# A change to a kernel

A Trainium2 kernel in raw Bass. Each change is traced through the code before it is run; then its result is given, and at the end why.

## The inputs

From the reference program:

~~~python
D_MODEL = 1024
BATCH = 1
SEQ = 128
DEPTH = 1
DEC_BATCH = 1
DEC_SEQ = 256
PAST_LEN = 128
GRID_W = 64
EPS = 1e-6
GLA_HEADS = 4
GLA_DK = 64
GLA_DV = 128
GLA_GATE_RANK = 16
GLA_GATE_NORM = 16.0
GLA_CHUNK = 32
GLA_KEY_W = GLA_HEADS * GLA_DK
GLA_VAL_W = GLA_HEADS * GLA_DV
MLA_HEADS = 4
Q_LORA = 256
KV_LORA = 128
NOPE_DIM = 64
ROPE_DIM = 32
V_DIM = 128
QK_DIM = NOPE_DIM + ROPE_DIM
MLA_OUT_W = MLA_HEADS * V_DIM
ROPE_THETA = 10000.0
ATTN_BLOCK = 128
MIX_W = GLA_VAL_W + MLA_OUT_W
IN_WIDTHS = (GLA_KEY_W, GLA_KEY_W, GLA_VAL_W, GLA_VAL_W, GLA_GATE_RANK, GLA_GATE_RANK, Q_LORA, KV_LORA, ROPE_DIM)
D_IN = sum(IN_WIDTHS)
N_EXPERTS = 64
TOP_K = 8
N_GROUPS = 8
TOPK_GROUPS = 4
D_EXPERT = 256
ROUTED_SCALE = 2.5
MOE_BLOCK = 128
kernel_name = 'hybrid_gla_mla_moe_diffusion_step'
~~~

The reference program's inputs, by name, type and shape:

~~~text
x_prompt: float32 [1, 128, 1024]
x_sample: float32 [1, 256, 1024]
c: float32 [1, 1024]
state_gla_fwd: float32 [1, 1, 4, 64, 128]
state_gla_bwd: float32 [1, 1, 4, 64, 128]
cache_mla_ckv: float32 [1, 1, 128, 128]
cache_mla_krope: float32 [1, 1, 128, 32]
c_ctx: float32 [1024]
w_ada: float32 [1, 1024, 6144]
b_ada: float32 [1, 6144]
g_norm1: float32 [1, 1024]
g_norm2: float32 [1, 1024]
w_in: float32 [1, 1024, 1984]
w_gk_fwd: float32 [1, 16, 256]
b_gk_fwd: float32 [1, 256]
w_gk_bwd: float32 [1, 16, 256]
b_gk_bwd: float32 [1, 256]
g_gla_out: float32 [1, 128]
g_q_lora: float32 [1, 256]
w_uq: float32 [1, 256, 384]
g_kv_lora: float32 [1, 128]
w_ukv: float32 [1, 128, 768]
g_qk_q: float32 [1, 96]
g_qk_k: float32 [1, 96]
w_out: float32 [1, 1024, 1024]
w_router: float32 [1, 1024, 64]
b_router: float32 [1, 64]
w_exp_gate: float32 [1, 64, 1024, 256]
w_exp_up: float32 [1, 64, 1024, 256]
w_exp_down: float32 [1, 64, 256, 1024]
w_sh_gate: float32 [1, 1024, 256]
w_sh_up: float32 [1, 1024, 256]
w_sh_down: float32 [1, 256, 1024]
~~~

## The kernel

This version passes the check below. Parts that the changes do not touch are left out, as marked.

~~~python
from contextlib import ExitStack
import numpy as np
import concourse.bass as bass
from concourse import mybir
F32 = mybir.dt.float32
F32R = mybir.dt.float32r
BF16 = mybir.dt.bfloat16
I32 = mybir.dt.int32
ALU = mybir.AluOpType
ACT = mybir.ActivationFunctionType
AX = mybir.AxisListType
P = 128
D = 1024
NC = D // P
NT = 3
# ... lines 16 to 18 left out
MH, NOPE, ROPE, VD = 4, 64, 32, 128
QK = NOPE + ROPE
# ... lines 21 to 40 left out
def shape_constants():
    i = np.arange(P)
    ident = np.eye(P, dtype=np.float32)
    before = (i[:, None] <= i[None, :]).astype(np.float32)
    after = (i[:, None] >= i[None, :]).astype(np.float32)
# ... lines 46 to 52 left out
    c = np.stack([cos, cos], 2).reshape(2, P, ROPE).transpose(1, 0, 2).reshape(P, 2 * ROPE)
    s = np.stack([-sin, sin], 2).reshape(2, P, ROPE).transpose(1, 0, 2).reshape(P, 2 * ROPE)
    spread = np.arange(PAIR) % 4 * 8 + np.arange(PAIR) // 4 % 8
    slot = np.broadcast_to(spread.astype(np.float32), (P, PAIR))
    earlier = np.broadcast_to((np.arange(NG)[None, :] < np.arange(NG)[:, None]).reshape(1, NG * NG), (P, NG * NG))
    over = np.broadcast_to(np.arange(NOVER).astype(np.float32), (P, NOVER))
    percol = np.arange(P)[:, None]
    last = 2 * NE * TOK
    key = -np.arange(NE).astype(np.float32)
    key[list(PINNED)] = -last * np.arange(1, len(PINNED) + 1)
    minus = np.broadcast_to(key, (P, NE))
# ... lines 64 to 69 left out
    rankof = np.broadcast_to(ranks.reshape(1, -1), (P, QMAIN))
    turned = np.array([0, 2, 1, 0])[None, :]
    within = np.where(wide, turned, quarter % 2).reshape(1, -1)
    qoff = np.broadcast_to(QTR * np.concatenate([within, (np.arange(QOVER) % 2)[None]], 1), (P, QMAIN + QOVER))
# ... lines 74 to 78 left out
    return np.ascontiguousarray(np.concatenate(
# ... lines 80 to 95 left out
for _n, _w in (("g_gla_out", GDV), ("g_q_lora", QL), ("g_kv_lora", KL), ("g_qk_q", QK), ("g_qk_k", QK), ("b_router", NE)):
# ... lines 97 to 103 left out
def build(nc, A, O):
    ctx = ExitStack()
    with ctx:
        base = (nc.sbuf_base + 63) // 64 * 64
        def at(name, off, shape, dt=F32):
            return nc.alloc_sbuf_tensor_at(name, shape, dt, offset=base + int(off * KB))
        def sem(name):
            return ctx.enter_context(nc.semaphore(name))
        keep = at("keep", 0, [P, KEEP_W])
        small = at("small", 2.5, [P, 600])
        x_sb = at("x_sb", 10, [P, NT, D])
# ... lines 115 to 122 left out
        mixed = at("mixed", 34, [P, NT, D])
        mla = at("mla", 46, [P, NT, QL + KL + ROPE])
        val = at("val", 50.875, [P, 4, MH, VD])
        key = at("key", 58.875, [P, 4, MH, QK])
        qry = at("qry", 64.875, [P, NT, MH, QK])
        keyT = at("keyT", 69.375, [QK, MH, 4 * P])
        qryT = at("qryT", 77.375, [QK, MH, TOK])
# ... lines 130 to 138 left out
        w_out = at("w_out", 124, [P, NC, D])
        decay_p = at("decay_p", 94, [P, 4, TOK])
        decay_m = at("decay_m", 100, [P, 4, TOK])
        kend = at("kend", 106, [P, 4, 2, P])
        kendT = at("kendT", 110, [P, 4, 2, P])
        attn = at("attn", 114, [P, 2, 2, 2, P])
        state0 = at("state0", 118, [P, 2, 2, GDV])
        state1 = at("state1", 120, [P, 4, 2, GDV])
        ada1 = at("ada1", 156, [P, NC, 2, 512])
# ... lines 148 to 162 stand in the diff
        TCW, o = {}, 0
        for n, (_, w) in CW.items():
            if n not in KEEP + LATE:
                TCW[n] = (o, w)
                o += w
        def tc(n):
            return tconst[:, TCW[n][0]:TCW[n][0] + TCW[n][1]]
        def row(n):
            return rows[:, RW[n][0]:RW[n][0] + RW[n][1]]
        small_used = [0]
        def sm(*shape):
            n = int(np.prod(shape))
            a = small[:, small_used[0]:small_used[0] + n]
            small_used[0] += n
            if len(shape) == 2:
                a = a.rearrange("p (a b) -> p a b", b=shape[1])
            if len(shape) == 3:
                a = a.rearrange("p (a b c) -> p a b c", b=shape[1], c=shape[2])
            return a
        ccol = cols[:, 0:16].rearrange("p (s c) -> p s c", s=2)
        g1col = cols[:, 16:24]
# ... lines 184 to 189 stand in the diff
        r1 = sm(NT)
        t1 = sm(NT)
        modc = sm(2 * NC, 2)
        scale1 = sm(NC, 2)
        wgk = at("wgk", 6.5, [P, P])
        lrT = at("lrT", 7.5, [P, TOK])
        lrM = at("lrM", 4.875, [P, NT, 4, 32])
        ss2, v2, r2, t2 = sm(2, NT), sm(2, NT), sm(2, NT), sm(2, NT)
        ssk, vk, rk, tk = sm(4, MH), sm(4, MH), sm(4, MH), sm(4, MH)
        ssq, vq, rq, tq = sm(NT, MH), sm(NT, MH), sm(NT, MH), sm(NT, MH)
        sso, vo, ro, to = sm(NT, MH), sm(NT, MH), sm(NT, MH), sm(NT, MH)
        nmax, psum_p, rden = sm(NT, MH), sm(NT, MH), sm(NT, MH)
        gsm = sm(3, 12)
        gex = sm(3, 12)
        gtot = sm(2, NT)
        gqs = at("gqs", 9.0, [P, QK])
        ps = ctx.enter_context(nc.psum_tensor("ps", [P, 8, 512], F32))
        names = ("consts_in x_in cols_in w_mla_in w_qk_in w_v_in w_g_in w_u_in cache_in state_in brow_in bank0_zero modrow_zero "
                 "w_out_in silu_ready mod1_sb modT_done xn_ready h_ready xT_done xT_sb proj_done proj_sb "
# ... lines 209 to 218 stand in the diff
        xtmp = at("xtmp", 118, [P, D])
        w_router = at("w_router", 122, [P, NC, NE])
        x1 = at("x1", 46, [P, NT, D])
        sq3 = at("sq3", 186, [P, D])
        h2 = at("h2", 34, [P, NT, D])
        h2T = at("h2T", 62, [P, NC, TOK])
        xg = at("xg", 10, [P, 2, D])
        slot_row = at("slot_row", 9, [P, 2], I32)
        w_shgu = at("w_shgu", 94, [P, 2, NC, DE])
        w_shd = at("w_shd", 174, [P, 2, D])
# ... lines 229 to 231 left out
        acc = at("acc", 34, [P, NT, D])
# ... lines 233 to 239 left out
        raw_dn = [[at(f"raw_dn{k}{j}", ((110, 156), (164, 26))[k][j], [P, 2, D]) for j in range(2)] for k in range(2)]
        yhigh = at("yhigh", 124, [P, 2, D], F32R)
        ylow = at("ylow", 132, [P, 2, D], F32R)
        xs = at("xs", 62, [P, NC, PAIR])
        ys = at("ys", 70, [P, 2, D], F32R)
        yscaled = at("yscaled", 70, [P, 2, D])
# ... lines 246 to 258 left out
        gt2 = at("gt2", 18, [P, 2, D])
        h2_dram = nc.dram_tensor("h2_spill", [TOK, D], F32, kind="Internal").ap()
        mod_dram = nc.dram_tensor("mod_spill", [4, 2, D], F32, kind="Internal").ap()
# ... lines 262 to 286 left out
        slots = sm(4)
        gtok, gslot = slots[:, 0:2], slots[:, 2:4]
        next_slots = sm(4)
        gtmp = sm(2, 2 * QPU)
# ... lines 291 to 293 left out
        ss3, v3, r3, t3 = sm(NT), sm(NT), sm(NT), sm(NT)
        ssa, va = sm(1), sm(1)
        names2 = ("x1_in w_router_in shgu_in shd_in late_in x1_ready sq_done h2_ready "
# ... lines 297 to 299 left out
                 "turned ast_ready y_done yh_done yl_done scat_done acc_done").split()
        S.update({n: sem(n) for n in names2})
        xg_in = [sem(f"xg_in{k}") for k in range(2)]
        gu_in = [sem(f"gu_in{k}") for k in range(2)]
        dn_in = [sem(f"dn_in{k}") for k in range(2)]
        block = ctx.enter_context(nc.Block())
        lat = [(0, 0), (1, 1), (1, 2)]
        misc = (["lrT"] + [f"z{k}" for k in range(4)] + ["ckvT", "cqT0", "cqT1"]
# ... lines 308 to 312 left out
                + ["pos", "key", "tabR", "tabP", "tabG", "tabJ", "tabK", "start"])
# ... lines 314 to 318 left out
            freed_no[n] = freed_all
        proj = ([f"mla{t}" for t in range(NT)] + [f"qk{k}" for k in range(4)] + [f"v{t}" for t in range(NT)]
                + ["g0", "g1", "s0"] + [f"s1{h}" for h in range(MH)] + ["g2"] + [f"s2{h}" for h in range(MH)])
        proj_no = {n: k for k, n in enumerate(proj)}
        wo = [f"wo{t}{n}" for t in range(NT) for n in range(2)] + [f"sg{t}" for t in range(NT)]
        wo_no = {n: k for k, n in enumerate(wo)}
# ... lines 325 to 331 stand in the diff
            return ps[:, proj_no[n] % 4, 0:w]
        def wbank(n):
            return ps[:, (4, 2, 3)[wo_no[n] % 3], :]
        def hbank(n, w=512):
            return ps[:, hr_no[n] % 2, 0:w]
        combos = [(0, 0), (1, 0), (0, 1), (1, 2)]
# ... lines 338 to 342 left out
        def rbank(n):
            return ps[:, 4 + rest_no[n] % 4, :]
# ... lines 345 to 348 left out
        def _(sp):
            def load(dst, src, s, n=16):
                sp.dma_start(dst, src).then_inc(S[s], n)
            load(keep[:, 0:P], A["c_keep"][:, 0:P], "consts_in")
            load(x_sb[:, 0, :], A["x_prompt"][0], "x_in")
            load(x_sb[:, 1:3, :], A["x_sample"][0].rearrange("(t p) d -> p t d", p=P), "x_in")
            load(cols[:, 0:44], A["c_cols"], "cols_in")
            w_ada = rows_pc(A["w_ada"][0], 6 * D)
            w_in = A["w_in"][0].rearrange("(c p) n -> p c n", p=P)
            low, high = slice(0, NC // 2), slice(NC // 2, NC)
            for h in range(2):
                for c in range(NC):
                    if h:
                        sp.wait_ge(S["ada1_used"], c + 1)
                    cols_ = w_ada[:, c, 0:2 * D].rearrange("p (j n) -> p j n", j=2)[:, :, h * 512:(h + 1) * 512]
                    sp.dma_start(ada1[:, c], cols_).then_inc(ada1_in[c], 16)
                if not h:
                    load(w_mla[:, low], w_in[:, low, 1536:1984], "w_mla_in")
            load(w_qk[:, low], w_in[:, low, 0:512], "w_qk_in")
            load(w_mla[:, high], w_in[:, high, 1536:1984], "w_mla2_in")
            load(w_qk[:, high], w_in[:, high, 0:512], "w_qk2_in")
            load(tconst[:], A["c_trunk"], "consts_in")
            load(keep[:, P:], A["c_keep"][:, P:], "consts_in")
            load(rows[:], A["c_rows"].partition_broadcast(P), "consts_in")
            load(wgk[:], A["c_wgk"], "consts_in")
            load(krope[:, 3, :], A["cache_mla_krope"][0, 0], "cache_in")
            load(ckvn[:, 3, :], A["cache_mla_ckv"][0, 0], "cache_in")
            load(w_v[:], w_in[:, :, 512:1024], "w_v_in")
            load(w_g[:], w_in[:, :, 1024:1536], "w_g_in")
# ... lines 378 to 395 stand in the diff
                    sp.wait_ge(S["proj_done"], proj_no["qk3"] + 1)
                    load(state0[:, 0], A["state_gla_fwd"][0, 0].rearrange("(b h) k v -> (h k) b v", h=2), "state_in")
                    load(state0[:, 1], A["state_gla_bwd"][0, 0].rearrange("(b h) k v -> (h k) b v", h=2), "state_in")
                    sp.wait_ge(S["ckv_ready"], 1)
# ... lines 400 to 409 stand in the diff
            load(x1[:, 0, :], A["x_prompt"][0], "x10_in")
            sp.wait_ge(S["mod_out"], 16 * 8)
            for s in range(2):
                load(gt1[:, s], mod_dram[0, s:s + 1].partition_broadcast(P), "gt1_in")
            for s in range(2):
                load(add2[:, s], mod_dram[1, s:s + 1].partition_broadcast(P), "nm_in")
                load(mul2[s][:], mod_dram[2, s:s + 1].partition_broadcast(P), "nm_in")
# ... lines 417 to 420 left out
            sp.dma_start(x1[:, 1:3, :], A["x_sample"][0].rearrange("(t p) d -> p t d", p=P)).then_inc(S["x1_in"], 16)
            sp.wait_ge(S["misc_done"], misc_no["o2"] + 1)
            sp.wait_ge(S["out_done"], 64)
            sp.dma_start(w_router[:], rows_pc(A["w_router"][0], NE)).then_inc(S["w_router_in"], 16)
# ... lines 425 to 430 left out
            def gate_up_of(e):
                return A["c_gate_up"][e].rearrange("p (c n) -> p c n", c=NC)
            def down_of(e):
                return A["w_exp_down"][0, e].rearrange("(p c) n -> p c n", c=2)
# ... lines 435 to 437 left out
            sp.dma_start(w_shgu[:, 0], rows_pc(A["w_sh_gate"][0], DE)).then_inc(S["shgu_in"], 16)
            sp.dma_start(w_shgu[:, 1], rows_pc(A["w_sh_up"][0], DE)).then_inc(S["shgu_in"], 16)
            sp.dma_start(late[:], A["c_late"]).then_inc(S["late_in"], 16)
            sp.dma_start(raw_dn[0][0][:], down_of(PINNED[0])).then_inc(dn_in[0], 16)
            for t in range(NT):
# ... lines 443 to 448 left out
                if t == 0:
                    for s in range(2):
                        sp.dma_start(gt2[:, s], mod_dram[3, s:s + 1].partition_broadcast(P)).then_inc(S["gt2_in"], 16)
            sp.dma_start(w_shd[:], A["w_sh_down"][0].rearrange("(p c) n -> p c n", c=2)).then_inc(S["shd_in"], 16)
# ... lines 453 to 480 left out
            for k, (n, t) in enumerate(last_order):
                sp.wait_ge(S["y_ready"], k + 1)
                dst = O["y_prompt"][0] if t == 0 else O["y_sample"][0, (t - 1) * P:t * P]
                sp.dma_start(dst[:, n * 512:(n + 1) * 512], x1[:, t, n * 512:(n + 1) * 512]).then_inc(S["y_out"], 16)
# ... lines 485 to 487 left out
        def _(pe):
            def mm(out, l, r, first, last):
                return nc.tensor.matmul(out, l, r, start=first, stop=last)
# ... lines 491 to 501 left out
                    pe.wait_ge(S["proj_sb"], k - 3)
                return pbank(n)
            ada_next = [0]
            def ada(n=1):
                for _ in range(n):
# ... lines 507 to 520 stand in the diff
                pe.wait_ge(ada1_in[c], 16 * (h + 1))
                for j in range(2):
                    for q in range(2):
                        r = 32 * (2 * j + q)
                        last = mm(ps[r:r + 2, 4 * h, 0:256], silu_c[:, c, :], ada1[:, c, j, q * 256:(q + 1) * 256], c == 0, c == NC - 1)
                last.then_inc(S["ada1_used"], 1)
            def mod_t(h):
# ... lines 528 to 530 left out
                for k in range(4):
                    rows_ = ident[0:98, 32 * (k // 2):32 * (k // 2) + 66].rearrange("p (j s) -> p j s", s=2)[:, 0::32, :]
                    last = mm(ps[:, 5 if h else 3, 16 * h + 4 * k:16 * h + 4 * k + 4], mod1[0:98, h, k % 2 * P:(k % 2 + 1) * P], rows_, True, True)
# ... lines 534 to 542 left out
            def qk_rows(k, cs=range(NC)):
                if cs[0] == 0 and k:
                    pe.wait_ge(S["lr_sb"], NT)
# ... lines 546 to 550 left out
            def x_turn(k):
                if k >= 4:
                    pe.wait_ge(S["xT_sb"], k - 3)
                for t in range(NT):
                    last = nc.tensor.transpose(ps[:, 4 + k % 4, t * P:(t + 1) * P], x_sb[:, t, k * P:(k + 1) * P], ident)
# ... lines 556 to 589 left out
            for k in range(4):
                qk_rows(k, second if k == 0 else range(NC))
                if k == 0:
                    pe.wait_ge(S["lr_sb"], NT)
# ... lines 594 to 597 left out
                if k > 1:
                    ada()
                if k == 1:
# ... lines 601 to 608 left out
                    for t in range(4):
                        last = nc.tensor.transpose(o[:, t * P:(t + 1) * P], ckvn[:, t, :], ident)
                    last.then_inc(S["misc_done"], 1)
                    pe.wait_ge(S["cqn_ready"], 1)
                    for c in range(2):
                        o = open_misc(f"cqT{c}")
# ... lines 615 to 624 stand in the diff
                for n in range(2):
                    o = open_misc(f"kv{t}{n}")
                    mm(o[:, 0:384], ckvnT[:, t * P:(t + 1) * P], w_ukv[:, n * 384:(n + 1) * 384], True, True)\
                        .then_inc(S["misc_done"], 1)
            pe.wait_ge(S["misc_sb"], freed_no["cqT1"])
            for t in range(NT):
                o = open_misc(f"qm{t}")
                for c in range(2):
                    last = mm(o[:, 0:MH * QK], cqT[:, c, t * P:(t + 1) * P], w_uq[:, c, :], c == 0, c == 1)
                last.then_inc(S["misc_done"], 1)
            ada()
            for t in (1, 2):
                token_rows(f"v{t}", t, w_v)
                ada(2)
            pe.wait_ge(S["w_g_in"], 16)
            token_rows("g0", 0, w_g)
            ada(2)
            pe.wait_ge(S["key_ready"], 1)
            for h in range(MH):
                o = open_misc(f"keyT{h}")
                for t in range(4):
                    last = nc.tensor.transpose(o[0:QK, t * P:(t + 1) * P], key[:, t, h, :], ident)
                last.then_inc(S["misc_done"], 1)
            pe.wait_ge(S["qry_ready"], 1)
            for h in range(MH):
                o = open_misc(f"qryT{h}")
                for t in range(NT):
                    last = nc.tensor.transpose(o[0:QK, t * P:(t + 1) * P], qry[:, t, h, :], ident)
                last.then_inc(S["misc_done"], 1)
            ada()
# ... lines 655 to 664 left out
            def gla_scores(t):
                o = [open_misc(f"A{t}{par}") for par in range(2)]
# ... lines 667 to 676 left out
            def gla_out(t):
                pe.wait_ge(S["attn_ready"], t + 1)
# ... lines 679 to 703 left out
            ada()
            pe.wait_ge(S["qe_ready"], 1)
            gla_scores(0)
            pe.wait_ge(S["kend_ready"], 1)
            for n in range(2):
                o = open_misc(f"kendT{n}")
# ... lines 710 to 719 stand in the diff
                o = open_misc(f"U{n}")
                for m in range(2):
                    k = 2 * n + m
                    for h in range(GH):
                        r = h % 2 * GDK
                        last = mm(o[r:r + GDK, (m * 2 + h // 2) * GDV:(m * 2 + h // 2 + 1) * GDV],
# ... lines 726 to 741 left out
            def mixed_t(t):
                pe.wait_ge(S["mix_done"], t + 1)
# ... lines 744 to 748 left out
            def out_half(t, n, cs=range(NC)):
                k = wo_no[f"wo{t}{n}"]
                if cs[0] == 0:
                    pe.wait_ge(S["misc_sb"], freed_no[f"mT{t}1"])
                    if k == 0:
                        pe.wait_ge(S["ada2_sb"], 2)
# ... lines 755 to 759 left out
                for c in cs:
                    if k == 0 and c == 4:
                        pe.wait_ge(S["w_out2_in"], 16)
                    last = mm(o, mixedT[:, c, t % 2 * P:(t % 2 + 1) * P], w_out[:, c, n * 512:(n + 1) * 512], c == 0, c == NC - 1)
# ... lines 764 to 779 left out
            def router(t):
# ... lines 781 to 783 left out
                for c in range(NC):
                    last = mm(o, h2T[:, c, t * P:(t + 1) * P], w_router[:, c, :], c == 0, c == NC - 1)
# ... lines 786 to 844 left out
            def gate_slots(first, bank=3):
                for k in range(first == 0, 2) if isinstance(first, int) else range(2):
                    for t in range(NT):
                        g = gmov[:, t, first + k, :] if isinstance(first, int) else gmov[:, t, bass.ds(first + k, 1), :].rearrange("p a b -> p (a b)")
                        last = mm(ps[:, bank, PAIR + k * GCOL:PAIR + (k + 1) * GCOL], pick[:, t, k * P:(k + 1) * P], g, t == 0, t == NT - 1)
# ... lines 850 to 857 left out
            o = open_misc("key")
# ... lines 859 to 878 left out
            for t in range(NT):
                last = mm(ps[:, 1, PAIR:PAIR + GCOL], first_pick[:, t, :], gmov[:, t, 0, :], t == 0, t == NT - 1)
# ... lines 881 to 891 left out
            mm(o[0:NE, 0:1], strict[0:NE, 0:NE], ntile[0:NE], True, True).then_inc(S["misc_done"], 1)
# ... lines 893 to 914 left out
            def tokens_t(half, n, first=False):
                bank = 2 if first and n else 4 + 2 * half + n
                for c in range(4):
                    last = nc.tensor.transpose(ps[:, bank, c * P:(c + 1) * P], xg[:, half, 4 * n + c::NC], ident)
# ... lines 919 to 921 left out
            def up(p, half, wide):
# ... lines 923 to 925 left out
                for c in range(NC):
# ... lines 927 to 930 left out
                    for a, b, j in columns(wide):
                        last = mm(ps[a:b, 0, :], xs[:, c, half * P + a:half * P + b], raw_gu[half][j][:, c, :], c == 0, c == NC - 1)
                last.then_inc(S["up_done"], 1)
            def turn(p, half, more):
# ... lines 935 to 939 left out
                for f in range(2):
                    last = nc.tensor.transpose(ps[:, 3, f * P:(f + 1) * P], act_a[:, f::2], ident)
                last.then_inc(S["turned"], 1)
            def down(p, half, wide):
# ... lines 944 to 947 left out
                for n in range(2):
                    for f in range(2):
                        for a, b, j in columns(wide):
                            last = mm(ps[a:b, 1 + n, :], ast[:, f, a:b], raw_dn[half][j][:, f, n * 512:(n + 1) * 512], f == 0, f == 1)
                    last.then_inc(S["y_done"], 1)
            def scatter(p, half, ks, rest_rows=0):
# ... lines 954 to 958 left out
                for k in ks:
# ... lines 960 to 966 left out
                    for z in range(2):
                        last = mm(ps[:, 4 + (6 * half + k) % 4, :], place[:, 1 - half, t * P:(t + 1) * P],
                                  ys[:, z, n * 512:(n + 1) * 512], z == 0, z == 1)
                    last.then_inc(S["scat_done"], 1)
            def scaled(k, unit, opens):
                n, t = last_order[k]
                h = slice(n * 512, (n + 1) * 512)
                if opens:
                    mm(ps[:, last_bank[k], :], place[:, unit, t * P:(t + 1) * P], yhigh[:, min(t, 1), h], True, False)
                    return mm(ps[:, last_bank[k], :], place[:, unit, t * P:(t + 1) * P], ylow[:, min(t, 1), h], False, False)
                return mm(ps[:, last_bank[k], :], place[:, unit, t * P:(t + 1) * P].bitcast(F32), yscaled[:, min(t, 1), h], False, True)
# ... lines 978 to 1070 left out
        def _(act):
            chain = [0]
            def own(i):
                chain[0] += 1
                i.then_inc(S["act_chain"], 1)
                act.wait_ge(S["act_chain"], chain[0])
# ... lines 1077 to 1093 left out
            for t in range(NT):
                i = nc.scalar.activation(sq[:, 0:D], x_sb[:, t, :], ACT.Square, accum_out=ss1[:, t:t + 1])
# ... lines 1096 to 1098 left out
            for c in range(NC):
                act.wait_ge(S["xT_done"], c + 1)
                nc.scalar.copy(hT[:, c, :], ps[:, 4 + c % 4, 0:TOK]).then_inc(S["xT_sb"], 1)
            for t in range(NT):
                act.wait_ge(S["proj_done"], proj_no[f"mla{t}"] + 1)
                nc.scalar.copy(lrM[:, t], pbank(f"mla{t}")[:, 0:32].unsqueeze(1).to_broadcast([P, 4, 32])).then_inc(S["lr_sb"], 1)
# ... lines 1105 to 1116 left out
            nc.scalar.activation(decay_p[:], decay_p[:], ACT.Ln, bias=1.0).then_inc(S["gate_l"], 1)
# ... lines 1118 to 1125 left out
            root(vk, tk, rk)
            take("v1", v_sb[:, 1, :])
            root(vq, tq, rq)
# ... lines 1129 to 1134 left out
            for h in range(MH):
                i = nc.scalar.activation(prob0[:, h, :], pbank("s0")[:, h * P:(h + 1) * P], ACT.Exp,
                                         bias=nmax[:, 0, h:h + 1], accum_out=psum_p[:, 0, h:h + 1])
# ... lines 1138 to 1143 left out
            for t in (1, 2):
                if t == 2:
                    act.wait_ge(S["misc_done"], misc_no["p1T3"] + 1)
                for h in range(MH):
# ... lines 1148 to 1151 left out
                    nc.scalar.activation(prob[:, h, :], pbank(f"s{t}{h}", TOK), ACT.Exp,
                                         bias=nmax[:, t, h:h + 1], accum_out=psum_p[:, t, h:h + 1])\
# ... lines 1154 to 1163 left out
            nc.scalar.activation(g_sb[:, 2, :], g_sb[:, 2, :], ACT.Silu).then_inc(S["g2_act"], 1)
            nc.scalar.preload_act_table_set("natural_log_exp_and_others")
            root(vo[:, 2], to[:, 2], ro[:, 2])
            def norm2(t):
# ... lines 1168 to 1170 left out
                h = slice(512 if t == 2 else 0, D)
# ... lines 1172 to 1210 left out
            def silu(p, half):
# ... lines 1212 to 1214 left out
                nc.scalar.activation(sil[:], ps[:, 0, 0:DE], ACT.Silu).then_inc(S["silu_done"], 1)
            def take_turned(p, half):
# ... lines 1217 to 1219 left out
                nc.scalar.copy(ast[:].rearrange("p f s -> p (f s)"), ps[:, 3, 0:2 * P]).then_inc(S["ast_ready"], 1)
            def high_y(p, half):
                u = 2 * p + half
                act.wait_ge(S["scat_done"], 6 * u + 6)
                for n in range(2):
                    act.wait_ge(S["y_done"], 2 * u + n + 3)
                    nc.scalar.copy(ys[:, 0, n * 512:(n + 1) * 512], ps[:, 1 + n, :]).then_inc(S["yh_done"], 1)
            def tokens(p, half):
                act.wait_ge(S["xt_done"], 4 * p + 2 * half + 1)
                nc.scalar.copy(xs[:, 0:4, half * P:(half + 1) * P], ps[:, 4 + 2 * half, :].rearrange("p (c s) -> p c s", c=4))\
# ... lines 1230 to 1269 left out
        def _(dve):
            V = nc.vector
            chain = [0]
            def own(i):
                chain[0] += 1
                i.then_inc(S["dve_chain"], 1)
                dve.wait_ge(S["dve_chain"], chain[0])
# ... lines 1277 to 1281 left out
                own(V.tensor_tensor(t, t, v, ALU.mult))
                own(V.tensor_scalar(t, t, -0.5, 1.5, ALU.mult, ALU.add))
                own(V.tensor_tensor(r, r, t, ALU.mult))
            def take(n):
                dve.wait_ge(S["misc_done"], misc_no[n] + 1)
                return mbank(n)
# ... lines 1288 to 1303 stand in the diff
            dve.wait_ge(S["silu_g"], 1)
            own(V.tensor_scalar(cexp, cexp, 1.0, None, ALU.add))
            own(V.reciprocal(cexp, cexp))
            V.tensor_tensor(silu_c.rearrange("p c s -> p s c"), cexp, ccol, ALU.mult).then_inc(S["silu_ready"], 1)
            dve.wait_ge(S["rn_ln"], 1)
            V.tensor_scalar(v1, ss1, 1.0 / D, EPS, ALU.mult, ALU.add).then_inc(S["rn_in"], 1)
# ... lines 1310 to 1313 left out
            for h in range(2):
                dve.wait_ge(S["ada1_used"], NC * (h + 1))
                V.tensor_copy(mod1[0:98, h], ps[0:98, 4 * h, 0:256]).then_inc(S["mod1_sb"], 1)
                dve.wait_ge(S["modT_done"], h + 1)
                a, b = 4 * h, 4 * h + 4
                turned = ps[:, 5 if h else 3, 16 * h:16 * h + 16].rearrange("p (c j s) -> p c j s", j=2, s=2)
# ... lines 1320 to 1340 left out
            for t in range(NT):
                last = V.scalar_tensor_tensor(ckvn[:, t, :], mla[:, t, QL:QL + KL], r2[:, 1, t:t + 1], row("g_kv_lora"),
                                              ALU.mult, ALU.mult)
            last.then_inc(S["ckv_ready"], 1)
            for t in range(NT):
                last = V.scalar_tensor_tensor(mla[:, t, 0:QL], mla[:, t, 0:QL], r2[:, 0, t:t + 1], row("g_q_lora"),
# ... lines 1347 to 1357 left out
            own(V.tensor_scalar(gqs[:], row("g_qk_q"), QK ** -0.5, None, ALU.mult))
# ... lines 1359 to 1378 left out
            for t in range(4):
                for n in range(2):
                    i = take(f"kv{t}{n}")[:, 0:384].rearrange("p (h w) -> p h w", w=NOPE + VD)
                    V.tensor_copy(key[:, t, 2 * n:2 * n + 2, 0:NOPE], i[:, :, 0:NOPE])
                    freed(V.tensor_copy(val[:, t, 2 * n:2 * n + 2, :], i[:, :, NOPE:]))
            for t in range(NT):
                i = take(f"qm{t}")
                freed(V.tensor_copy(qry[:, t].rearrange("p h w -> p (h w)"), i[:, 0:MH * QK]))
# ... lines 1387 to 1392 left out
            def qk_norm(z, n, ss, v, t, r, gain, first):
                w = z[:].rearrange("p t h w -> p (t h) w")
                q = sq2[:, 0:n * MH * QK].rearrange("p (a w) -> p a w", w=QK)
                own(V.tensor_tensor(q, w, w, ALU.mult))
                own(V.tensor_reduce(ss.rearrange("p t h -> p (t h)"), q, AX.X, ALU.add))
                V.tensor_scalar(v, ss, 1.0 / QK, EPS, ALU.mult, ALU.add).then_inc(S["rn_in"], 1)
                if first:
                    mod_rows(0)
                root(v, t, r)
                own(V.tensor_tensor(w, w, r.rearrange("p t h -> p (t h)").unsqueeze(2).to_broadcast([P, n * MH, QK]), ALU.mult))
                own(V.tensor_tensor(w, w, gain.unsqueeze(1).to_broadcast([P, n * MH, QK]), ALU.mult))
                for k in range(2):
                    rot = z[:, 1 + k, :, NOPE:]
                    c = tc("cos")[:, k * ROPE:(k + 1) * ROPE].unsqueeze(1).to_broadcast([P, MH, ROPE])
                    s = tc("sin")[:, k * ROPE:(k + 1) * ROPE].rearrange("p (a b i) -> p a b i", a=2, b=2)
                    a = sq2[:, 0:MH * ROPE].rearrange("p (h w) -> p h w", h=MH)
                    b = sq2[:, MH * ROPE:2 * MH * ROPE].rearrange("p (h w) -> p h w", h=MH)
                    b4 = b.rearrange("p h (a b i) -> p h a b i", a=2, b=2)
                    r4 = rot.rearrange("p h (a b i) -> p h a b i", a=2, b=2)
                    V.tensor_tensor(a, rot, c, ALU.mult)
                    for half in range(2):
                        last = V.tensor_tensor(b4[:, :, :, half, :], r4[:, :, :, 1 - half, :],
                                               s[:, :, half, :].unsqueeze(1).to_broadcast([P, MH, 2, ROPE // 4]), ALU.mult)
# ... lines 1416 to 1425 stand in the diff
            for h in range(MH):
                i = take(f"qryT{h}")
                freed(V.tensor_copy(qryT[:, h, :], i[0:QK, 0:TOK]))
            dve.wait_ge(S["qe_ready"], 1)
            for k, (d, t) in enumerate(combos):
# ... lines 1431 to 1454 left out
            def gla_masks(t):
# ... lines 1456 to 1458 left out
                for par in range(2):
                    i = take(f"A{t}{par}").rearrange("p (a d j) -> p a d j", a=2, d=2)
# ... lines 1461 to 1484 left out
            def mix_b(t):
# ... lines 1486 to 1490 left out
                V.tensor_tensor(mixed[:, t, 0:512], mixed[:, t, 0:512], g_sb[:, t, :], ALU.mult).then_inc(S["mix_done"], 1)
# ... lines 1492 to 1547 left out
            def norm2(t):
                s = min(t, 1)
                r = r3[:, t:t + 1]
                if t == 2:
                    dve.wait_ge(S["sq_half"], 1)
                    own(V.tensor_scalar(va, ssa, 1.0 / D, EPS, ALU.mult, ALU.add))
                dve.wait_ge(S["sq_done"], t + 1)
                V.tensor_scalar(v3[:, t:t + 1], ss3[:, t:t + 1], 1.0 / D, va if t == 2 else EPS, ALU.mult, ALU.add).then_inc(S["rn_in"], 1)
# ... lines 1556 to 1573 left out
            def route(a, b):
# ... lines 1575 to 1578 left out
                own(V.tensor_tensor(select[:, a:b], score[:, a:b], row("b_router").unsqueeze(1).to_broadcast([P, n, NE]), ALU.add))
# ... lines 1580 to 1645 left out
            i = take("key")
            own(V.tensor_copy(ncol[0:NE], i[0:NE, NE:NE + 2]))
            freed(V.tensor_scalar(kcmp[0:NE], i[0:NE, 0:NE], ncol[0:NE, 0:1], None, ALU.is_gt))
            dve.wait_ge(S["misc_sb"], freed_no["key"])
# ... lines 1650 to 1673 left out
            o = ps[:, 1, PAIR:PAIR + GCOL]
# ... lines 1675 to 1704 left out
            def gate_slots(p, bank=3):
                dve.wait_ge(S["gates_done"], p + 1)
                o = ps[:, bank, PAIR:PAIR + 2 * GCOL].rearrange("p (k g) -> p k g", k=2)
# ... lines 1708 to 1717 left out
            o = ps[:, 1, PAIR + GCOL:PAIR + 2 * GCOL]
# ... lines 1719 to 1740 left out
            def tokens(p, half, bank=None):
                dve.wait_ge(S["xt_done"], 4 * p + 2 * half + 2)
                V.tensor_copy(xs[:, 4:8, half * P:(half + 1) * P], ps[:, bank or 5 + 2 * half, :].rearrange("p (c s) -> p c s", c=4))\
                    .then_inc(S["xs_dve"], 1)
            def gated(p, half):
# ... lines 1746 to 1748 left out
                V.scalar_tensor_tensor(act_a[:], ps[:, 0, DE:2 * DE], gslot[:, half:half + 1], sil[:], ALU.mult, ALU.mult)\
# ... lines 1750 to 1758 left out
            def low_y(p, half):
                u = 2 * p + half
                for n in range(2):
                    dve.wait_ge(S["yh_done"], 2 * u + n + 1)
                    h = slice(n * 512, (n + 1) * 512)
                    V.tensor_tensor(ys[:, 1, h], ps[:, 1 + n, :], ys[:].bitcast(F32)[:, 0, h], ALU.subtract).then_inc(S["yl_done"], 1)
            def add_scattered(p, half):
                i = 2 * p + half
                for k in range(6):
                    dve.wait_ge(S["scat_done"], 6 * i + k + 1)
                    a = acc[:, k // 2, k % 2 * 512:(k % 2 + 1) * 512]
                    V.tensor_tensor(a, a, ps[:, 4 + (6 * half + k) % 4, :], ALU.add).then_inc(S["acc_done"], 1)
# ... lines 1771 to 1779 left out
            for k in range(6):
                dve.wait_ge(S["scat_done"], 6 + k + 1)
                V.tensor_copy(acc[:, k // 2, k % 2 * 512:(k % 2 + 1) * 512], ps[:, 4 + (6 + k) % 4, :]).then_inc(S["acc_done"], 1)
# ... lines 1783 to 1788 left out
            def scaled_y(p, half):
                u = 2 * p + half
                dve.wait_ge(S["scat_done"], 6 * u + 6)
                for n in range(2):
                    dve.wait_ge(S["y_done"], 2 * u + n + 3)
                    h = slice(n * 512, (n + 1) * 512)
                    for s in (1, 0):
                        last = V.tensor_tensor(yscaled[:, s, h], ps[:, 1 + n, :], gt2[:, s, h], ALU.mult)
# ... lines 1797 to 1862 left out
            with dve.Fori(final, n_pairs) as p:
# ... lines 1864 to 1875 left out
                for k, (n, t) in enumerate(last_order):
                    dve.wait_ge(S["scat_done"], 12 * p + 13 + k)
                    h = slice(n * 512, (n + 1) * 512)
                    V.tensor_tensor(x1[:, t, h], x1[:, t, h], ps[:, last_bank[k], :], ALU.add).then_inc(S["y_ready"], 1)
        @block.gpsimd
# ... lines 1881 to 1887 stand in the diff
                i = G.tensor_copy(krope[:, t, :], mla[:, t, QL + KL:])
                i.then_inc(S["pool_chain"], 1)
            pool.wait_ge(S["pool_chain"], NT)
            for t in range(4):
                i = G.tensor_copy(key[:, t, :, NOPE:], krope[:, t, :].unsqueeze(1).to_broadcast([P, MH, ROPE]))
# ... lines 1893 to 1900 stand in the diff
                    .then_inc(S["mix_ready"], 1)
            for t in range(2):
                pool.wait_ge(S["proj_sb"], proj_no[f"g{t}"] + 1)
                gain(t)
            for t in range(NT):
                pool.wait_ge(S["misc_sb"], freed_no[f"A{t}1"])
                G.tensor_tensor(attn[:, :, :, 0], attn[:, :, :, 0], attn[:, :, :, 1], ALU.add).then_inc(S["attn_ready"], 1)
            pool.wait_ge(S["g2_act"], 1)
            gain(2)
            def gather(p):
                pool.wait_ge(S["row_ready"], p + 1)
                pool.sem_inc(S["row_taken"], 1)
                for half in range(2):
                    G.indirect_dma_start(xg[:, half], None, h2_dram, bass.IndirectOffsetOnAxis(ap=slot_row[:, half:half + 1], axis=0),
# ... lines 1915 to 1917 left out
            G.memset(xg[:], 0.0).then_inc(S["pool_chain"], 1)
# ... lines 1919 to 1921 left out
            G.indirect_dma_start(xg[:, 0], None, h2_dram, bass.IndirectOffsetOnAxis(ap=slot_row[:, 0:1], axis=0),
# ... lines 1923 to 1926 left out
            G.indirect_dma_start(xg[:, 1], None, h2_dram, bass.IndirectOffsetOnAxis(ap=slot_row[:, 1:2], axis=0),
# ... lines 1928 to 1930 left out
                gather(p + 1)
            pool.wait_ge(S["tables_ready"], 1)
            final = pool.value_load(jobs[0:1, NJOB + 1:NJOB + 2], min_val=NMAIN // 2 - 1, max_val=NUNIT // 2 - 1)
            with pool.Fori(SPLIT, final) as p:
                pool.wait_ge(S["xt_done"], 4 * p + 4)
# ... lines 1936 to 1943 stand in the diff
    import concourse.bacc as _bacc
    from concourse import mybir as _mybir
    from concourse.bass_utils import run_bass_kernel_spmd as _run
    a = {n: _np.ascontiguousarray(v) for n, v in inputs.items()}
    arrays = {n: a[n] for n in _WHOLE}
    pc = lambda v: v.reshape(P, NC)
    cp = lambda v: v.reshape(NC, P).T
    arrays["c_cols"] = _np.ascontiguousarray(_np.concatenate(
        [pc(a["c_ctx"]), pc(a["c"][0]), cp(a["g_norm1"][0]), cp(a["b_ada"][0, 0:D]), cp(a["b_ada"][0, D:2 * D]),
         a["b_gk_fwd"][0].reshape(2, P).T, a["b_gk_bwd"][0].reshape(2, P).T], 1))
    arrays["c_rows"] = _np.concatenate([a[n][0] for n in ("g_gla_out", "g_q_lora", "g_kv_lora", "g_qk_q", "g_qk_k",
                                                          "b_router")])[None]
    gates = _np.zeros((2, 2, 32, P), _np.float32)
    gates[0, :, 0:16] = a["w_gk_fwd"][0].reshape(16, 2, P).transpose(1, 0, 2)
    gates[1, :, 16:32] = a["w_gk_bwd"][0].reshape(16, 2, P).transpose(1, 0, 2)
# ... lines 1959 to 1964 stand in the diff
    arrays["c_late"] = _np.ascontiguousarray(_np.concatenate([part(n) for n in LATE], 1))
    arrays["c_trunk"] = _np.ascontiguousarray(_np.concatenate([part(n) for n in CW if n not in KEEP + LATE], 1))
    nc = _bacc.Bacc("TRN2", target_bir_lowering=False, num_devices=1)
    A = {n: nc.dram_tensor(f"in_{n}", v.shape, _mybir.dt.from_np(v.dtype), kind="ExternalInput").ap()
         for n, v in arrays.items()}
    O = {n: nc.dram_tensor(f"out_{n}", s, _mybir.dt.float32, kind="ExternalOutput").ap() for n, s in _OUTS}
    build(nc, A, O)
    r = _run(nc, [{f"in_{n}": v for n, v in arrays.items()}], core_ids=[0])
    return tuple(r.results[0][f"out_{n}"] for n, _ in _OUTS)
~~~

## The check

Each version is built for the chip and then run in the instruction-level simulator with its race detector on. The run must end, and the outputs must be finite and agree with the reference within bounds. A version can fail by a data race, a semaphore race, a deadlock, NaN or inf, wrong values, a read of memory that it has not written, or a refusal by the build. The simulator fills memory that was never written with NaN and refuses most reads of bytes that still belong to an earlier tile.

## Change 1, to the kernel above

~~~diff
--- before.py
+++ after.py
@@ -148,15 +148,19 @@
         ada2 = [at("ada2a", 156, [P, 2 * D]), at("ada2b", 179, [P, 2 * D])]
         w_uq = at("w_uq", 164, [P, 2, MH * QK])
         w_ukv = at("w_ukv", 167, [P, MH * (NOPE + VD)])
-        modrow = at("modrow", 171, [P, 2, 512])
-        g2m = at("g2m", 175, [P, 512])
+        modg = at("modg", 171, [P, 2 * 512 + 256])
+        modrow = modg[:, 0:2 * 512].rearrange("p (j m) -> p j m", j=2)
+        g2m = modg[:, 2 * 512:]
+        gate2_w = [at(f"gate2_w{k}", 69.375 + 4 * k, [P, D]) for k in range(2)]
+        gate2_t = at("gate2_t", 77.375, [P, D])
+        gate2_acc = [at("gate2_ctx", 34, [P, D]), at("gate2_own", 38, [P, D])]
         v_sb = at("v_sb", 187, [P, NT, GH * GDV])
         g_sb = at("g_sb", 193, [P, NT, GH * GDV])
         qkT = at("qkT", 199, [P, 4, TOK])
         stateP = at("stateP", 199, [P, 2, 2, GH, GDV])
         mod1 = at("mod1", 34, [P, 2, 256])
         sq = at("sq", 42, [P, D])
-        sq2 = at("sq2", 34, [P, 4 * MH * QK])
+        sq2 = at("sq2", 10, [P, 4 * MH * QK])
         osq = at("osq", 184, [P, GH * GDV])
         ident, strict, ones = (keep[:, k * P:(k + 1) * P] for k in range(3))
         slotrow = keep[:, 3 * P:3 * P + PAIR]
@@ -184,6 +188,7 @@
         bcol = cols[:, 24:40].rearrange("p (j c) -> p j c", j=2)
         gkcol = cols[:, 40:44]
         silu_c = sm(NC, 2)
+        turn_v = sm(3)
         cexp = sm(2, NC)
         ss1 = sm(NT)
         v1 = sm(NT)
@@ -209,10 +214,11 @@
                  "ada1_used misc_done misc_sb misc_act rn_in rn_ln rn_out cqn_ready ckv_ready gate_e gate_l gate_d "
                  "decay_ready qe_ready kend_ready smp_ready krope_ready key_ready qry_ready max_ready prob_ready "
                  "silu_g mix_ready ada2_done ada2_sb dve_chain act_chain pool_chain out_done zero_ready w_mla2_in w_qk2_in mod_cols mod_out gt1_in nm_in x10_in wo_done wo_sb hr_done hr_sb "
-                 "mix_done lr_sb attn_ready w_out2_in g2_act").split()
+                 "mix_done lr_sb attn_ready w_out2_in g2_act gate2_mac gate2_done").split()
         S = {n: sem(n) for n in names}
         ada1_in = [sem(f"ada1_in{k}") for k in range(NC)]
         ada2_in = [sem(f"ada2_in{k}") for k in range(2)]
+        gate2_in = [sem(f"gate2_in{k}") for k in range(2)]
         gt1 = at("gt1", 164, [P, 2, D])
         add2 = at("add2", 172, [P, 2, D])
         mul2 = [at("mul2p", 28, [P, D]), at("mul2s", 180, [P, D])]
@@ -325,7 +331,8 @@
         hr = [f"{n}{t}{x}" for t in range(NT) for n, x in (("h", 0), ("h", 1), ("r", ""))] \
             + [f"sa{t}" for t in range(NT)]
         hr_no = {n: k for k, n in enumerate(hr)}
-        NADA = 16
+        NADA = NC + NC // 2
+        GATE2_MACS = 4 * NC
         def mbank(n, w=512):
             return ps[:, 5 + misc_no[n] % 3, 0:w]
         def pbank(n, w=512):
@@ -378,18 +385,26 @@
             sp.wait_ge(S["ada1_used"], 2 * NC)
             load(w_uq[:], A["w_uq"][0].rearrange("(p c) n -> p c n", c=2), "w_u_in")
             load(w_ukv[:], A["w_ukv"][0], "w_u_in")
-            bias = A["b_ada"][0:1, 2 * D:].rearrange("a (j n m) -> a j n m", n=4, m=512)
             sp.wait_ge(S["modrow_zero"], 1)
             for n in range(4):
-                load(modrow[32 * n:32 * n + 2], bias[:, :, n].partition_broadcast(2), "brow_in")
-            for n in range(2):
-                load(g2m[32 * n:32 * n + 2], A["g_norm2"][0:1, n * 512:(n + 1) * 512].partition_broadcast(2), "brow_in")
+                load(modg[32 * n:32 * n + 2], A["c_mod"][n:n + 1].partition_broadcast(2), "brow_in")
+            def load_gate2(c):
+                sp.dma_start(gate2_w[c % 2][:], w_ada[:, c, 5 * D:6 * D]).then_inc(gate2_in[c % 2], 16)
+            for c in range(2):
+                load_gate2(c)
             for k in range(NADA):
-                j, c = k // NC, k % NC
+                if 2 <= k < NC:
+                    sp.wait_ge(S["gate2_mac"], 4 * (k - 1))
+                    load_gate2(k)
                 if k > 1:
                     sp.wait_ge(S["ada2_done"], k - 1)
-                sp.dma_start(ada2[k % 2][:], w_ada[:, c, (2 + 2 * j) * D:(4 + 2 * j) * D]).then_inc(ada2_in[k % 2], 16)
-                if k == 12:
+                if k < NC:
+                    src = w_ada[:, k, 2 * D:4 * D]
+                else:
+                    src = w_ada[:, 2 * (k - NC):2 * (k - NC) + 2, 4 * D:5 * D]
+                dst = ada2[k % 2][:] if k < NC else ada2[k % 2][:].rearrange("p (c n) -> p c n", c=2)
+                sp.dma_start(dst, src).then_inc(ada2_in[k % 2], 16)
+                if k == 9:
                     sp.wait_ge(S["proj_done"], proj_no["v2"] + 1)
                     load(w_out[:, low], rows_pc(A["w_out"][0], D)[:, low], "w_out_in")
                 if k == 7:
@@ -400,10 +415,12 @@
                     sp.dma_start(O["new_ckv"][0, 0], ckvn[:, 0, :]).then_inc(S["out_done"], 16)
                     sp.dma_start(O["new_krope"][0, 0], mla[:, 0, QL + KL:]).then_inc(S["out_done"], 16)
             sp.wait_ge(S["ada2_sb"], 2)
-            for j in range(2):
-                for n in range(4):
-                    sp.dma_start(mod_dram[2 * j + n // 2, :, n % 2 * 512:(n % 2 + 1) * 512], modrow[32 * n:32 * n + 2, j])\
-                        .then_inc(S["mod_out"], 16)
+            for n in range(4):
+                sp.dma_start(mod_dram[n // 2, :, n % 2 * 512:(n % 2 + 1) * 512], modrow[32 * n:32 * n + 2, 0])\
+                    .then_inc(S["mod_out"], 16)
+            for n in range(4):
+                sp.dma_start(mod_dram[2:4, :, n * 256:(n + 1) * 256].rearrange("w s m -> s w m"),
+                             modrow[32 * n:32 * n + 2, 1].rearrange("s (w m) -> s w m", w=2)).then_inc(S["mod_out"], 16)
             sp.wait_ge(S["proj_done"], proj_no["g2"] + 1)
             load(w_out[:, high], rows_pc(A["w_out"][0], D)[:, high], "w_out2_in")
             sp.wait_ge(S["out_done"], 32)
@@ -507,14 +524,25 @@
                     k = ada_next[0]
                     if k >= NADA:
                         return
-                    j, c = k // NC, k % NC
                     pe.wait_ge(ada2_in[k % 2], 16 * (k // 2 + 1))
-                    if j and c == 0:
-                        pe.wait_ge(S["ada2_sb"], j)
-                    for n in range(4):
-                        last = mm(ps[32 * n:32 * n + 2, 4, :], silu_c[:, c, :], ada2[k % 2][:, n * 512:(n + 1) * 512], c == 0, c == NC - 1)
+                    if k < NC:
+                        for n in range(4):
+                            last = mm(ps[32 * n:32 * n + 2, 4, :], silu_c[:, k, :], ada2[k % 2][:, n * 512:(n + 1) * 512], k == 0, k == NC - 1)
+                    else:
+                        if k == NC:
+                            pe.wait_ge(S["ada2_sb"], 1)
+                        for c in (2 * (k - NC), 2 * (k - NC) + 1):
+                            for n in range(4):
+                                w = ada2[k % 2][:, c % 2 * D + n * 256:c % 2 * D + (n + 1) * 256]
+                                last = mm(ps[32 * n:32 * n + 2, 4, 0:256], silu_c[:, c, :], w, c == 0, c == NC - 1)
                     last.then_inc(S["ada2_done"], 1)
                     ada_next[0] += 1
+            def gate2_sum():
+                pe.wait_ge(S["gate2_mac"], GATE2_MACS)
+                for v in range(2):
+                    for n in range(4):
+                        last = mm(ps[32 * n:32 * n + 2, 4, 256:512], turn_v[:, 1 - v:3 - v], gate2_acc[v][:, n * 256:(n + 1) * 256], v == 0, v == 1)
+                last.then_inc(S["gate2_done"], 1)
             pe.wait_ge(S["silu_ready"], 1)
             pe.wait_ge(S["bank0_zero"], 1)
             def ada1_piece(h, c):
@@ -615,10 +643,9 @@
                         for t in range(NT):
                             last = nc.tensor.transpose(o[:, t * P:(t + 1) * P], mla[:, t, c:QL:2], ident)
                         last.then_inc(S["misc_done"], 1)
-                    ada()
             pe.wait_ge(S["w_v_in"], 16)
             token_rows("v0", 0, w_v)
-            ada(2)
+            ada()
             pe.wait_ge(S["w_u_in"], 32)
             pe.wait_ge(S["misc_sb"], freed_no["ckvT"])
             for t in range(4):
@@ -710,10 +737,9 @@
                 for m in range(4):
                     last = nc.tensor.transpose(o[:, m * P:(m + 1) * P], kend[:, 2 * n + m // 2, m % 2, :], ident)
                 last.then_inc(S["misc_done"], 1)
-            ada()
+            gate2_sum()
             scores(1, (3,))
             token_rows("g2", 2, w_g, range(4))
-            ada()
             pe.wait_ge(S["misc_act"], 2)
             pe.wait_ge(S["proj_sb"], proj_no["v2"] + 1)
             for n in range(2):
@@ -1288,16 +1314,16 @@
             def freed(i):
                 i.then_inc(S["misc_sb"], 1)
             def mod_rows(j):
-                dve.wait_ge(S["ada2_done"], NC * (j + 1))
-                dve.wait_ge(S["brow_in"], 16 * 6)
+                dve.wait_ge(S["ada2_done"], NADA if j else NC)
+                if j:
+                    dve.wait_ge(S["gate2_done"], 1)
+                dve.wait_ge(S["brow_in"], 16 * 4)
                 m = modrow[0:98, j]
                 last = V.tensor_tensor(m, m, ps[0:98, 4, :], ALU.add)
                 if j:
                     own(last)
-                    for n in range(2):
-                        m = modrow[32 * n:32 * n + 2, 1]
-                        last = V.scalar_tensor_tensor(m, m, 1.0, g2m[32 * n:32 * n + 2], ALU.add, ALU.mult)
-                        own(last) if not n else None
+                    m = modrow[0:98, 1, 0:256]
+                    last = V.scalar_tensor_tensor(m, m, 1.0, g2m[0:98], ALU.add, ALU.mult)
                 last.then_inc(S["ada2_sb"], 1)
             V.memset(ps[:, 4, TOK:], 0.0)
             V.memset(ps[:, 0, :], 0.0).then_inc(S["bank0_zero"], 1)
@@ -1416,10 +1442,11 @@
                     own(last)
                     own(V.tensor_tensor(rot, a, b, ALU.add))
             dve.wait_ge(S["krope_ready"], 1)
-            qk_norm(key, 4, ssk, vk, tk, rk, row("g_qk_k"), True)
+            qk_norm(key, 4, ssk, vk, tk, rk, row("g_qk_k"), False)
             dve.sem_inc(S["key_ready"], 1)
-            qk_norm(qry, NT, ssq, vq, tq, rq, gqs[:], False)
+            qk_norm(qry, NT, ssq, vq, tq, rq, gqs[:], True)
             dve.sem_inc(S["qry_ready"], 1)
+            dve.wait_ge(S["gate2_mac"], GATE2_MACS)
             for h in range(MH):
                 i = take(f"keyT{h}")
                 freed(V.tensor_copy(keyT[:, h, :], i[0:QK, :]))
@@ -1881,7 +1908,10 @@
         def _(pool):
             G = nc.gpsimd
             pool.wait_ge(S["ada1_used"], 2 * NC)
-            G.memset(modrow[:], 0.0).then_inc(S["modrow_zero"], 1)
+            G.memset(modg[:], 0.0).then_inc(S["modrow_zero"], 1)
+            G.memset(turn_v, 0.0).then_inc(S["gate2_mac"], 1)
+            pool.wait_ge(S["gate2_mac"], 1)
+            G.memset(turn_v[:, 1:2], 1.0).then_inc(S["gate2_mac"], 1)
             pool.wait_ge(S["cache_in"], 32)
             pool.wait_ge(S["proj_sb"], proj_no["mla2"] + 1)
             for t in range(NT):
@@ -1893,8 +1923,25 @@
                 i.then_inc(S["pool_chain"], 1)
             pool.wait_ge(S["pool_chain"], NT + 4)
             pool.sem_inc(S["krope_ready"], 1)
+            pool.wait_ge(S["silu_ready"], 1)
+            def gate2_piece(c):
+                w = gate2_w[c % 2][:]
+                pool.wait_ge(gate2_in[c % 2], 16 * (c // 2 + 1))
+                if c:
+                    pool.wait_ge(S["gate2_mac"], 4 * c)
+                dst = (gate2_t[:], w) if c else (gate2_acc[0][:], gate2_acc[1][:])
+                for v in range(2):
+                    G.tensor_scalar(dst[v], w, silu_c[:, c, v:v + 1], None, ALU.mult).then_inc(S["gate2_mac"], 1)
+                if c:
+                    pool.wait_ge(S["gate2_mac"], 4 * c + 2)
+                    for v in range(2):
+                        G.tensor_tensor(gate2_acc[v][:], gate2_acc[v][:], dst[v], ALU.add).then_inc(S["gate2_mac"], 1)
+            for c in range(NC - 2):
+                gate2_piece(c)
             pool.wait_ge(S["qe_ready"], 1)
             G.memset(stateP[:], 0.0).then_inc(S["zero_ready"], 1)
+            for c in range(NC - 2, NC):
+                gate2_piece(c)
             def gain(t):
                 gw = g_sb[:, t, :].rearrange("p (h w) -> p h w", h=GH)
                 G.tensor_tensor(gw, gw, row("g_gla_out").unsqueeze(1).to_broadcast([P, GH, GDV]), ALU.mult)\
@@ -1936,8 +1983,8 @@
                 gather(p + 1)
 _OUTS = [("y_prompt", (1, P, D)), ("y_sample", (1, 2 * P, D)), ("new_fwd", (1, 1, GH, GDK, GDV)),
          ("new_bwd", (1, 1, GH, GDK, GDV)), ("new_ckv", (1, 1, P, KL)), ("new_krope", (1, 1, P, ROPE))]
-_WHOLE = ("x_prompt", "x_sample", "state_gla_fwd", "state_gla_bwd", "cache_mla_ckv", "cache_mla_krope", "w_ada", "b_ada",
-          "g_norm2", "w_in", "w_uq", "w_ukv", "w_out", "w_router", "w_exp_down", "w_sh_gate",
+_WHOLE = ("x_prompt", "x_sample", "state_gla_fwd", "state_gla_bwd", "cache_mla_ckv", "cache_mla_krope", "w_ada",
+          "w_in", "w_uq", "w_ukv", "w_out", "w_router", "w_exp_down", "w_sh_gate",
           "w_sh_up", "w_sh_down")
 def kernel(**inputs):
     import numpy as _np
@@ -1959,6 +2006,9 @@
     arrays["c_wgk"] = gates.reshape(P, P)
     halves = [a[n][0].reshape(NE, P, NC, 1, DE) for n in ("w_exp_gate", "w_exp_up")]
     arrays["c_gate_up"] = _np.concatenate(halves, 3).reshape(NE, P, 2 * NC * DE)
+    b = a["b_ada"][0].reshape(6, D)
+    arrays["c_mod"] = _np.concatenate([b[2:4].reshape(4, 512), b[4].reshape(4, 256), b[5].reshape(4, 256),
+                                       a["g_norm2"][0].reshape(4, 256)], 1)
     const = shape_constants()
     part = lambda n: const[:, CW[n][0]:CW[n][0] + CW[n][1]]
     arrays["c_keep"] = _np.ascontiguousarray(_np.concatenate([part(n) for n in KEEP], 1))
~~~

### Trace

1. Hunks in order.
- Buffers: `modg` at 171 replaces `modrow`/`g2m`. New `gate2_w` at 69.375/73.375, `gate2_t` at 77.375, `gate2_acc` at 34/38. `sq2` moves 34 → 10.
- `turn_v = sm(3)`; semaphores `gate2_mac`, `gate2_done`, `gate2_in[2]`.
- `NADA` 16 → 12, `GATE2_MACS` = 32.
- SP: `c_mod` loads, `load_gate2`, new ada2 sources, new `mod_dram` stores.
- PE: `ada` split at k = 8, `gate2_sum` into bank 4 columns 256:512, `ada` calls removed.
- DVE: `mod_rows` waits and gain; `mod_rows(0)` moves from the key norm to the query norm; wait before `keyT`.
- Pool: memsets, eight `gate2_piece` calls.
- Host: `c_mod`; `b_ada` and `g_norm2` leave `_WHOLE`.

2. `modg` is 1280 fp32 = 5 KiB, 171..176. `w_ukv` ends at 170 and `ada2b` starts at 179. Pool waits `ada1_used` 16 before the memset, so ada1 (156..188) is dead. SP waits `modrow_zero` before the loads. The later `gt1` (164..172) and `add2` (172..180) loads wait `mod_out` 128. The new stores number 4 + 4, each 16, giving 128. `ada2_sb` 2 orders the `g2m` read before them. Closed.

3. Layout of `c_mod`: row n is 512 values of chunks 2/3 (chunk n//2, half n%2), then 256 each of chunk 4, chunk 5 and norm: 1280 values. `modrow[:, 1]` is therefore chunk 4 | chunk 5, and `g2m` starts at 1024. Four loads give `brow_in` 64, as waited. The stores put the two 256-halves into `mod_dram[2]` and `[3]` at `n * 256`; source `[2,2,256]` matches the destination `s w m`. The gain `(m + 1) * g2m` touches only 0:256, after `own(last)`. Correct.

4. Count of `gate2_mac`, incremented only by Pool. The memsets give 1, 2. Piece 0 adds 2 → 4. Piece 1 waits 4, scalars → 6, waits `4*1+2` = 6, adds → 8. Piece 5 ends at 24, piece 7 at 32. SP for load k waits `4*(k-1)`: k=2 waits 4 (piece 0 over), k=7 waits 24 (piece 5 over), each time the last user of that slot. `gate2_in[c%2]` targets are 16, 32, 48, 64, and a slot's next DMA is issued only after its previous value was consumed. No semaphore race here.

5. Is the in-place scalar a Pool hazard? For c ≥ 1, v=0 reads `w` into `gate2_t`, then v=1 reads and overwrites `w` with no wait. The Trainium skill (GPSIMD reference) says that each core finishes its share of N before starting N+1, and that the danger is reading partitions another core wrote. Both instructions use the same partitions, and this is read-then-write. The adds wait for both scalars, and the next piece waits for both adds. The second `turn_v` memset waits for the first. All operands are SBUF fp32, and the scalar is `[P,1]`. Likely closed.

6. Values: `turn_v` is [0,1,0]. v=0 takes columns 1:3 = [1,0] with acc 0; v=1 takes 0:2 = [0,1] with acc 1. Row 0 is the context sum and row 1 the own sum, matching `silu_c[:, c, v]`. The sum over c on Pool and over p on PE covers all 1024 rows.

7. Calls of `ada` in print: qk2 k=0, qk3 k=1, v0 k=2, after qm k=3, v1 4–5, v2 6–7, g0 8–9, after qryT 10, before `qe_ready` 11. That is 12 = `NADA`. The old printed calls also sum to 16, so no call is hidden. Sources for k ≥ 8 are two c rows of 1024, and PE slices `c % 2 * D + n * 256`. `ada2_in` at k=8 waits 80, the fifth DMA in slot 0. Correct.

8. PSUM bank 4: does a start flag break an open group? The PSUM page states that `first_mm` clears the whole bank in the written quadrants. Groups k=8..11 close before `gate2_sum`; n selects distinct quadrants; columns 0:256 keep their data. v=0 starts each quadrant and v=1 accumulates. k=8 waits `ada2_sb` 1, after the DVE read of the first set. DVE reads the second set after `ada2_done` 12 and `gate2_done`. Closed.

9. Can the moved `mod_rows(0)` deadlock? It needs `ada2_done` 8, hence v2 on PE. `pbank("v2")` is index 9 and needs `proj_sb` 6, i.e. through qk2. SP needs `gate2_mac` 24 by k=7, and Pool reaches 24 before its `qe_ready` wait. PE then blocks in g0's first ada until DVE passes `mod_rows(0)`. DVE has freed the kv and qm banks and passed the key norm; `rn_in` for the query precedes `mod_rows(0)`. No cycle. SP at k=9 waits for v2, which precedes ada 7 on PE.

10. DVE waits 32 before `keyT`; Pool needs `qe_ready` for pieces 6 and 7. Its increment is in omitted lines. On DVE, every line between that wait and DVE's own `qe_ready` wait is printed without an increment, so a DVE producer would be earlier. An ACT producer cannot be located. Load 7 is issued before SP's `ada2_done` wait at k=7. `mod_rows(1)` formerly needed the last ada after g2, and `gate2_sum` comes earlier than that on PE, so its wait for `gate2_done` adds no cycle.

11. Memory at 69.375..81.375: `keyT` and `qryT` are written only after the wait for 32, so Pool's work is over. Earlier tenants could be in the omitted allocations. The load gating suggests w_v and w_g under `w_out` and the 30 KiB of w_mla/w_qk under 94..124, away from here.

12. `gate2_acc` covers 34..42. `mod1` (34..36) was read by PE before h was complete, and Pool waits `proj_sb` for mla2, which follows. `mixed` overlaps both. GLA results follow `U`, after `gate2_sum` on PE, where matmuls complete in order. The first MLA write to `mixed[:, 0, 512:]` is omitted; its PE place relative to `gate2_sum` is not shown.

13. `sq2` is 6 KiB, 10..16, over `x_sb`. The transposes of `x_sb` precede the mla projections and every qk norm, and the residual is reloaded into `x1`. Pool's memset of `xg` follows `misc_sb` for A21, which is after the norms on DVE. Other tenants of 10..16 are not printed. `small` counts 393 columns through `gtot`; later ones are partly omitted, so no total can be formed.

14. Forecast: the counters, bank use, layouts and queue order all close, and no printed line gives a fault. The riskiest new access is PE's read of `gate2_acc` under `mixed`. On the GLA side PE order before `U` closes it; the MLA side rests on omitted lines. The move of `sq2` is second. A pass is expected, with a data race or overwritten scratch as the leftover risk.

Verdict before the run: it passes the check (chance of passing: 77 in 100).

### Result

The version passed the check. It also gave the right result on a Trainium2 chip.

## Why change 1 passed

A near version failed with a data race:

~~~text
RaceCondition: Single-core race (core 0)
WRITE(keyT_65) without proper synchronization with prior op READ(gate2_w0_90) which is Pool instruction #42, but this WRITE is only synchronized with Pool instructions through #37.
Prior Instruction I-5229 :  PL TensorTensor out=[dt.float32@gate2_own_94_set:[[1024, 128], [1, 1024]]] in=[dt.float32@gate2_own_94_set:[[1024, 128], [1, 1024]], dt.float32@gate2_w0_90_set:[[1024, 128], [1, 1024]]] op=AluOpType.add  update:S[gate2_mac]++1
Current Instruction I-3911 : DVE TensorCopy wait:S[misc_done]>=20 out=[dt.float32@keyT_65_set:[[2048, 96], [1, 512]]] in=[dt.float32@ps_set+3072:[[4096, 96], [1, 512]]]  update:S[misc_sb]++1
~~~

From that version to this one:

~~~diff
--- before.py
+++ after.py
@@ -1447,4 +1447,5 @@
             qk_norm(qry, NT, ssq, vq, tq, rq, gqs[:], True)
             dve.sem_inc(S["qry_ready"], 1)
+            dve.wait_ge(S["gate2_mac"], GATE2_MACS)
             for h in range(MH):
                 i = take(f"keyT{h}")
~~~

The change puts scratch for the Pool engine under buffers that DVE fills later. `gate2_w` holds 4 KiB at 69.375 and 4 KiB at 73.375, exactly the 8 KiB of `keyT`; `gate2_t` at 77.375 shares its bytes with `qryT`.

`take(f"keyT{h}")` waits only for `misc_done`, which says that PE finished its transposes. The pieces for c = 6 and 7 come after Pool's `qe_ready` wait, and no printed line ties PE's key transposes to them.

The added `dve.wait_ge(S["gate2_mac"], GATE2_MACS)` closes this. Pool raises `gate2_mac` by 2 in the memsets, 2 in piece 0 and 4 in each of seven pieces: 32, the value of `4 * NC`. DVE issues the copies in order behind the wait, so the `qryT` copies are covered too.

The near version lacks only that line. Its message names the `keyT` write against `READ(gate2_w0_90)` by a Pool add into `gate2_own`, with DVE synchronised only through Pool #37 while the read is #42. The gap of five fits the `stateP` memset plus the four instructions of piece 6, so piece 6 is likely the reader. The deciding rule, from the message, is that a write over bytes another engine reads must be ordered after that read. The `qryT` pair without the wait was not run.

The trace in hindsight. The forecast was right. Step 11 decided it: `keyT` and `qryT` "are written only after the wait for 32", and step 4's count reaches exactly 32. Step 14 ranked PE's read of `gate2_acc` under `mixed` as riskiest; the near run broke at `keyT`, which step 11 had closed.

The pass shows no race reported for the MLA write to `mixed` or the move of `sq2` to 10, and no deadlock through the `qe_ready` producer. Those parts of steps 10, 12 and 13 rested on left-out lines. Step 11's placing of `w_v`, `w_g`, `w_mla` and `w_qk` was a guess. The right result on the chip agrees with the bank 4 reasoning of step 8.

To carry over. When scratch for one engine is laid over a buffer that another engine fills later, check that the first overwrite waits for the scratch's last reader, not only for the producer of its own input, and recount the semaphore to that reader's value.
